# A change to a kernel

A Trainium2 kernel in raw Bass. Each change is traced through the code before it is run; then its result is given, and at the end why.

## The inputs

From the reference program:

~~~python
D_MODEL = 2048
BATCH = 1
SEQ = 256
DEPTH = 1
CONV_CH = 1024
CONV_K = 31
N_HEADS = 8
QK_NOPE = 128
QK_ROPE = 64
V_HEAD = 128
QK_HEAD = QK_NOPE + QK_ROPE
Q_LORA = 768
KV_LORA = 512
ATTN_CH = N_HEADS * V_HEAD
MIX_WIDTH = CONV_CH + ATTN_CH
IN_COLS = 2 * CONV_CH + Q_LORA + KV_LORA + QK_ROPE
ROPE_THETA = 10000.0
Q_BLOCK = 128
D_FF = ((8 * D_MODEL // 3 + 255) // 256) * 256
EPS = 1e-6
POOL_WIDTH = D_MODEL // 2
POOL_WINDOWS = (2, 4, 8, 16)
POOL_GROUP = POOL_WIDTH // len(POOL_WINDOWS)
LRU_WIDTH = D_MODEL // 2
LRU_HEADS = 8
LRU_HEAD_DIM = LRU_WIDTH // LRU_HEADS
CONV_WIDTH = 4
LRU_C = 8.0
MIX_WIDTH_2 = POOL_WIDTH + LRU_WIDTH
IN_PROJ_WIDTH = POOL_WIDTH + 2 * LRU_WIDTH
PEER_HEADS = 8
PEER_N_KEYS = 128
PEER_N_EXPERTS = PEER_N_KEYS * PEER_N_KEYS
PEER_D_KEY = 256
PEER_HALF = PEER_D_KEY // 2
PEER_TOPK = 16
PEER_CHUNK = 128
_drawn_inputs = setup_inputs
def setup_inputs(seed=0):
    out = dict(first_inputs(seed))
    for name, value in second_inputs(seed + 1).items():
        if name != "x":
            out[name + "_2"] = value
    return out
def setup_inputs(seed=0):
    import zlib
    import numpy as np
    out = dict(_drawn_inputs(seed))
    spreads = {}
    factors = {'conv_ln_b': 3.154,
     'norm1_g_2': 3.928,
     'pool_b_2': 7.617,
     'pool_scale_2': 18.987,
     'conv_b_2': 12.506,
     'gate_a_b_2': 64.0,
     'gate_x_b_2': 50.406,
     'norm2_g_2': 30.272,
     'norm_f_g_2': 7.851}
    for name, (base, spread) in spreads.items():
        noise = np.random.default_rng([zlib.crc32(name.encode()), seed]).standard_normal(out[name].shape)
        drawn = base * np.exp(spread * noise) if base else spread * noise
        out[name] = __import__('jax').numpy.asarray(drawn.astype(out[name].dtype))
    for name, factor in factors.items():
        out[name] = (out[name] * factor).astype(out[name].dtype)
    return out
~~~

## The kernel

This version passes the check below. Parts that the changes do not touch are left out, as marked.

~~~python
from contextlib import ExitStack
import numpy as np
import concourse.bass as bass
from concourse import mybir
ALU = mybir.AluOpType
ACT = mybir.ActivationFunctionType
AX = mybir.AxisListType
F32 = mybir.dt.float32
F32R = mybir.dt.float32r
I32 = mybir.dt.int32
U32 = mybir.dt.uint32
P = 128
S = 256
TT = S // P
D = 2048
DT = D // P
# ... lines 17 to 34 left out
PH = 8
NKEY = 128
TOPK = 16
HSLOTS = TT * TOPK
SLOTS = PH * HSLOTS
NEG = -3.0e38
HROWS = PH * TOPK
DENSE = 1024
GATHERED = D - DENSE
EARLY = 100
ADDED_ROWS = 114
PRODUCTS = TT * HROWS
def row_order():
    products = [("u", t, n, k) for t in range(TT) for n in range(PH) for k in range(TOPK)]
    sums = [("v", t, n, k) for t in range(TT) for n in range(PH) for k in range(TOPK)]
    order, taken, first = [], 0, 2 * TOPK
    for j, what in enumerate(products):
        order.append(what)
        if (j + 1 - first) * EARLY >= (taken + 1) * (PRODUCTS - first):
            order.append(sums[taken])
            taken += 1
# ... lines 56 to 62 stand in the diff
SCATTERED = ROW_AT["u", 1, 0, 8]
LATER = PRODUCTS + EARLY
ADDED_END = PRODUCTS + ADDED_ROWS
SUMMED_ROWS = PRODUCTS - ADDED_ROWS
ROWS_AT = {0: range(2), 2: range(2, 4), 8: range(4, 6), 20: range(6, 7), 24: range(7, 9), 31: range(9, 11), 37: range(11, 13),
           43: range(13, 17), SCATTERED: range(17, 18), LATER: range(18, 23)}
ROWS_LEFT = {SCATTERED: (4, 5, 6, 7, 8, 11, 12, 13, 14), LATER: range(18)}
ROWS_FREE = {2: 1, 8: 2, 20: 4, 24: 5, 31: 6, 37: 7, 43: PH}
ROWS_ALL = 23
ROWS_FROM = {}
ROWS_SIGNAL = [*range(18), *ROWS_LEFT[SCATTERED][0:5]]
def row_buffers():
    before, uses, count, plan = {}, {}, {}, []
    ring, base = [], 0
    for j, what in enumerate(ROW_ORDER):
        if j in ROWS_AT:
            turn = (j - base) % len(ring) if ring else 0
            kept = [b for b in [*ring[turn:], *ring[:turn]] if b not in ROWS_LEFT.get(j, ())]
            ring, base = [*ROWS_AT[j], *kept], j
        b = ring[(j - base) % len(ring)]
        signal = ROWS_SIGNAL[b]
        uses[signal] = uses.get(signal, 0) + 1
        user = row_user(*what)
        count[user] = count.get(user, 0) + 1
        plan.append((b, uses[signal], count[user], before.get(b, before.get(ROWS_FROM.get(b)))))
# ... lines 88 to 93 stand in the diff
    return min(SUMMED_ROWS, (m + 1) * SUMMED_ROWS // (NKEY - 6))
GROUP = 4
GROUPS = P // GROUP
TURNED = TOPK * (PH + 1)
def group_after(u, first):
    g, rest = divmod(u - first, 3)
    return g if rest == 0 and 0 <= g < GROUPS else None
RING = 4
TILE_HOMES = RING + 1
HIGHS = 3
UNIT = 2048
KU = 8
CG = 256
HCH = 16
CHUNKS = [(c, min(HCH, FT - c)) for c in range(0, FT, HCH)]
def unit_plan():
    seq = [("in1", 26, True), ("kraw", 1, False), ("ukv", HEADS // 2, False), ("uq", HEADS, False), ("out1", 16, True)]
    for j, (_, n) in enumerate(CHUNKS):
# ... lines 112 to 116 left out
    for name, n, split in seq:
        unit[name], piece[name], plain[name] = len(free), n_piece, n_plain
        for _ in range(n):
            loads.append({"uq": 4}.get(name, 1) + (loads[-RING] if len(loads) >= RING else 0))
            if split:
# ... lines 122 to 131 left out
NI = {name: n for n, (name, _) in enumerate(NORMS)}
WIDE = ("post", "ffn", "postf", "n1", "n2")
ADDED = ("post", "postf", "n2")
# ... lines 135 to 147 left out
    at, col = {}, 0
# ... lines 149 to 153 left out
def build(nc, A, out):
    PC, NPARAM = param_columns()
    with ExitStack() as ctx:
# ... lines 157 to 160 left out
        at = base
        for name, words in (("raw", RING * UNIT), ("whi", 4 * 1024), ("wlo", 4 * 1024), ("xhi", DT * S), ("xlo", DT * S),
                            ("res", DT * S), ("tmp", DT * S), ("mix", DT * S), ("arena", 10240), ("rest", 4736), ("spare", 960)):
            place[name] = at
            at += words * 4
        def sb(name, region, start, shape, dt=F32):
            return nc.alloc_sbuf_tensor_at(name, shape, dt, offset=place[region] + 4 * start)
# ... lines 168 to 185 left out
        small = keep("small", [P, 64])
        halfpi = keep("halfpi", [P, 1])
        expert = keep("expert", [P, SLOTS], I32)
        dots = keep("dots", [P, SLOTS])
# ... lines 190 to 205 left out
        conv_a = sb("conv_a", "arena", 0, [P, CT, S])
        conv_u = sb("conv_u", "arena", 2048, [P, CT, CPAD + S])
        q_lat = sb("q_lat", "arena", 4336, [P, QLT, S])
        kv_lat = sb("kv_lat", "arena", 5872, [P, KVT, S])
        k_raw = sb("k_raw", "arena", 6896, [P, S])
        sig = sb("sig", "arena", 7152, [P, 2, 2, S])
        sq_ln = sb("sq_ln", "arena", 2048, [P, CT, S])
        rot = sb("rot", "arena", 7152, [P, HEADS // 2, S])
        mean_b = sb("mean_b", "arena", 8176, [P, S])
        angle = sb("angle", "arena", 8432, [P, S])
        cosT = sb("cosT", "arena", 8688, [P, S])
        sinT = sb("sinT", "arena", 8944, [P, S])
        k_pe = sb("k_pe", "arena", 9200, [P, S])
# ... lines 219 to 221 left out
        v_tok = sb("v_tok", "xlo", 2048, [P, TT, HEADS * VH])
        h_split = sb("h_split", "arena", 0, [P, HCH, 2, S], F32R)
        hhi, hlo = h_split[:, :, 0, :], h_split[:, :, 1, :]
        silu = sb("silu", "arena", 2 * HCH * S, [P, 2, S])
        hid = sb("hid", "arena", 2 * HCH * S + 2 * S, [P, 2, S])
        LPAD = LCONV - 1
        p_u = sb("p_u", "arena", 0, [P, 8, WMAX + S])
        l_x = sb("l_x", "arena", 2176, [P, 8, LPAD + S])
        l_i = sb("l_i", "arena", 2176, [P, 8, S])
        l_gelu = sb("l_gelu", "arena", 4248, [P, 8, S])
        l_xc = sb("l_xc", "arena", 6296, [P, 8, S])
        win = sb("win", "arena", 8344, [P, WMAX + S])
        win2 = sb("win2", "arena", 8616, [P, WMAX + S])
        edge = sb("edge", "arena", 8888, [P, len(POOL_WINDOWS), WMAX])
        p_d = tmp[:, 0:8, :]
        l_m = tmp[:, 8:16, :]
# ... lines 238 to 243 stand in the diff
        homes = [("res", 0), ("res", D), ("tmp", D), ("arena", 2 * D), ("arena", 4 * D), ring[0]]
        homes += [("whi", 0), ("whi", D), ("wlo", 0), ("xlo", 0), ("xlo", D), ("wlo", D), ring[1]]
        homes += [ring[2], ring[3], ("mix", 0), ("mix", D), ("tmp", 0)]
        row = [sb(f"row{n}", region, start, [P, D]) for n, (region, start) in enumerate(homes)]
        homes = [*(("xhi", m * GATHERED) for m in range(4)), ("arena", 3 * D)]
        row += [sb(f"row{len(row) + n}", region, start, [P, GATHERED]) for n, (region, start) in enumerate(homes)]
        choice = sb("choice", "rest", choice_at, [P, TT, 2, HROWS])
        turned = sb("turned", "rest", turned_at, [P, 3, P])
        hot_homes = [("arena", 4 * D), ("arena", 4 * D + 2 * GROUP * NKEY), ("rest", sq_r_at)]
        hot_a = [sb(f"hot_a{m}", region, start, [P, GROUP, NKEY]) for m, (region, start) in enumerate(hot_homes)]
        hot_b = [sb(f"hot_b{m}", region, start + GROUP * NKEY, [P, GROUP, NKEY]) for m, (region, start) in enumerate(hot_homes)]
        HOTS = len(hot_homes)
        spread_all = sb("spread_all", "raw", 0, [P, TT, 5 * 16 * S])
        spread = [spread_all[:, t, 0:NKEY * P].rearrange("p (i c) -> p i c", i=NKEY) for t in range(TT)]
        tile_homes = [("arena", 2 * D), ("arena", 3 * D + DENSE), ("arena", 4 * D), ("arena", 4 * D + DENSE),
                      ("rest", choice_at)]
        high_homes = [("arena", 2 * D + DENSE), ("rest", choice_at + DENSE), ("rest", choice_at + 2 * DENSE)]
        v_tile = [sb(f"v_tile{m}", region, start, [P, DENSE]) for m, (region, start) in enumerate(tile_homes)]
        v_lo = [sb(f"v_lo{m}", region, start, [P, DENSE], F32R) for m, (region, start) in enumerate(tile_homes)]
        v_hi = [sb(f"v_hi{m}", region, start, [P, DENSE], F32R) for m, (region, start) in enumerate(high_homes)]
        spread_hi = sb("spread_hi", "spare", 0, [P, HIGHS, TT, P], F32R)
        low_homes = [("rest", 0), ("rest", TT * P), ("rest", choice_at + 3 * DENSE)]
        spread_lo = [sb(f"spread_lo{m}", region, start, [P, TT, P], F32R) for m, (region, start) in enumerate(low_homes)]
        gain_row = sb("gain_row", "raw", 2 * D, [P, D])
        gain_all = sb("gain_all", "raw", 3 * D, [P, D])
        scrap = sb("scrap", "raw", 0, [P, TT, D])
        diag = sb("diag", "rest", sq_sum_at, [P, 4, P])
        wq_homes = [("tmp", D), ("arena", 2 * D), ("arena", 4 * D), *ring, ("whi", 0), ("whi", D), ("wlo", 0)]
        wq_homes += [("xlo", 0), ("xlo", D), ("wlo", D), *ring[1:]]
        wq = [sb(f"wq{m}", region, start, [P, KU, 2, P]) for m, (region, start) in enumerate(wq_homes)]
        qh = sq_r
        sc = [sb(f"sc{t}", "xhi", t * 2 * PH * NKEY, [P, PH, 2, NKEY]) for t in range(TT)]
        work = sb("work", "spare", 0, [P, 2, NKEY])
# ... lines 277 to 289 left out
        def parts(pair):
            v = pl_all[:, pair * 1024:(pair + 1) * 1024].rearrange("p (f h s) -> p f h s", f=2, h=2)
# ... lines 292 to 312 left out
        sq_added = sem("sq_added")
# ... lines 314 to 371 left out
        lam_exp = sem("lam_exp")
# ... lines 373 to 384 left out
        wq_in += [s for s in [sem(f"wq_in{n}") for n in range(1, PH)] for _ in range(2)]
# ... lines 386 to 396 left out
        pool_step = sem("pool_step")
        row_signal = [sem(f"row_full{n}") for n in range(18)]
        row_full = [row_signal[ROWS_SIGNAL[n]] for n in range(ROWS_ALL)]
        dot_done = sem("dot_done")
        row_added = sem("row_added")
        row_summed = sem("row_summed")
        turned_done = sem("turned_done")
        turned_ready = sem("turned_ready")
        hot_ready = sem("hot_ready")
        hot_used = sem("hot_used")
        spread_ready = sem("spread_ready")
        tile_full = [*slot_full, x_in[0]]
        tile_hi, tile_lo = w_hi, w_lo
        spread_high, spread_low = x_hi, x_lo
        tile_used = sem("tile_used")
        dense_done = sem("dense_done")
# ... lines 413 to 419 stand in the diff
        fin_sq = sem("fin_sq")
        fin_inv = sem("fin_inv")
        fin_rstd = sem("fin_rstd")
        fin_out = sem("fin_out")
        stored = sem("stored")
        dve_step = sem("dve_step")
        const_step = sem("const_step")
        first_ready = const_step
        FIRST_READY = 4
        def landed(unit):
            return 16 * LOADS[unit]
        def tile_landed(m):
            n = m % TILE_HOMES
            earlier = max(LOADS[u] for u in range(len(LOADS)) if u % RING == n) if n < RING else 1
            return 16 * (earlier + m // TILE_HOMES + 1)
        def sq_count(n, t4):
            return sum(8 if m in WIDE else -(-k // 4) for m, k in NORMS[:n]) + t4 + 1
        def tiles_before(n):
            return sum(k for m, k in NORMS[:n] if m not in LATE)
# ... lines 439 to 456 left out
        def _(sp):
            for c in range(4):
                sp.dma_start(res[:, 4 * c:4 * c + 4, :], A["x"][:, 4 * c:4 * c + 4, :]).then_inc(x_in[c], 16)
            sp.dma_start(par[:], A["par"]).then_inc(par_in, 16)
            def slot_free(unit, i=None, step=0):
                if unit < RING:
                    return
                split, count = FREE[unit - RING]
                s = w_lo if split else plain_used
                if i is None:
                    sp.wait_ge(s, count)
                else:
                    sp.wait_ge(s, i * step + (count - step))
            def split_unit(unit, src, k=KU):
                dst = raw[:, unit % RING, 0:k * CG].rearrange("p (k c) -> p k c", k=k)
                sp.dma_start(dst, src).then_inc(slot_full[unit % RING], 16)
# ... lines 473 to 478 left out
            def groups(unit, n, parts, halves_first=False):
# ... lines 480 to 484 left out
                with sp.Fori(1, n) as i:
                    for j, (w, cols, step, k0, k) in enumerate(parts):
# ... lines 487 to 491 left out
            for u in range(UNIT0["kraw"] + 1):
                slot_free(u)
                sp.dma_start(raw[:, u % RING, :], A["w_in"][u]).then_inc(slot_full[u % RING], 16)
                if u == 3:
                    sp.dma_start(angle[:].bitcast(I32), A["positions"].broadcast_to([P, S])).then_inc(pos_in, 16)
            for n in range(HEADS // 2):
# ... lines 498 to 500 left out
                sp.dma_start(plain(u, KVT, c), block_of(A["w_ukv"], 0, KVT, n * c, c)).then_inc(slot_full[u % RING], 16)
            for m in range(HEADS):
# ... lines 503 to 505 left out
                for a in range(2):
                    for at, c, m in ((a * NOPE, 0, NOPE), (2 * NOPE + a * ROPE, NOPE, ROPE)):
                        src = block_of(A["w_uq"], half * QLT // 2, QLT // 2, (2 * n + a) * QK + c, m)
                        sp.dma_start(w[:, :, at:at + m], src).then_inc(slot_full[u % RING], 16)
            groups(UNIT0["out1"], 4, [(A["w_out"], j * CG, 2 * CG, 0, KU) for j in range(2)], True)
            for j, (t0, n) in enumerate(CHUNKS):
# ... lines 512 to 519 left out
            for n, w in enumerate(("gate_a_w_2", "gate_x_w_2")):
                u = UNIT0["gates"] + n
                slot_free(u)
                sp.dma_start(plain(u, 8, P), A[w][0].rearrange("h p c -> p h c")).then_inc(slot_full[u % RING], 16)
            for n in range(8, 12):
                if n == 11:
                    u = UNIT0["pool"]
                    slot_free(u)
                    sp.dma_start(plain(u, 4, 2, 2 * P), A["pool_w_2"][0].rearrange("g (k p) c -> p g k c", p=P))\
                        .then_inc(slot_full[u % RING], 16)
                group(in2_unit(n), A["w_in_2"], IN2_COLS[n])
            groups(UNIT0["out2"], 4, [(A["w_out_2"], j * CG, 2 * CG, 0, KU) for j in range(2)])
            sp.wait_ge(lru_y, 8)
            sp.dma_start(gain_d[:], A["norm2_g_2"].broadcast_to([P, D])).then_inc(zgain_in, 16)
            sp.wait_ge(pool_done, 4)
            sp.dma_start(keysT[:], A["peer_keys_2"]).then_inc(keys_in, 16)
            for m in range(15):
                if 3 <= m < 7:
                    slot_free(W0 + m - 3)
                elif m == 7:
                    sp.wait_ge(piece_used, PIECE0["out2"] + 32)
                elif m >= 13:
# ... lines 542 to 548 stand in the diff
                    sp.wait_ge(hot_used, TT * GROUPS)
                    sp.wait_ge(row_added, ADDED_ROWS)
                elif m >= TILE_HOMES:
                    sp.wait_ge(tile_used, m - TILE_HOMES + 1)
                if m == GAIN_AT:
                    sp.dma_start(gain_row[0:1, :], A["norm_f_g_2"].rearrange("(a n) -> a n", a=1)).then_inc(gain_in, 16)
                sp.dma_start(v_tile[m % TILE_HOMES][:], A["peer_v_dense"][m]).then_inc(tile_full[m % TILE_HOMES], 16)
            for t in range(TT):
                for q in range(4):
                    sp.wait_ge(fin_out, 4 * t + q + 1)
                    sp.dma_start(out[0, t * P:(t + 1) * P, q * 512:(q + 1) * 512], acc[:, t, q * 512:(q + 1) * 512])\
                        .then_inc(stored, 16)
            sp.wait_ge(stored, 4 * 16 * TT)
        @block.gpsimd
        def _(pool):
            steps = [0]
            def link(ins):
# ... lines 566 to 593 left out
            for m, name in enumerate(ADDED):
                sq = {"post": mix, "postf": mix}.get(name)
                n = sq_count(NI[name], -1)
                if m:
                    pool.wait_ge(norm_sum, NI[ADDED[m - 1]] + 1)
                pool.wait_ge(norm_sq, n + 2)
                a, b = (sq_r[:, 0], sq_r[:, 1]) if sq is None else (sq[:, 0:2, :], sq[:, 2:4, :])
                nc.gpsimd.tensor_tensor(sq_sum[:], a, b, ALU.add).then_inc(sq_added, 1)
                pool.wait_ge(sq_added, 6 * m + 1)
                with pool.Fori(1, 3) as i:
                    for j in range(2):
                        pool.wait_ge(norm_sq, i * 2 + (n + j + 1))
                        pool.sem_inc(pool_step, 1)
                        a = sq_r[:, j] if sq is None else two_tiles(sq, j, i)
                        nc.gpsimd.tensor_tensor(sq_sum[:], sq_sum[:], a, ALU.add).then_inc(sq_added, 1)
                        pool.wait_ge(sq_added, i * 2 + (6 * m + j))
                        pool.sem_inc(pool_step, 1)
                pool.wait_ge(norm_sq, n + 7)
# ... lines 612 to 617 stand in the diff
                    pool.wait_ge(sel_first, 1)
                elif (table == "u" and k == 0) or j == 8:
# ... lines 620 to 634 stand in the diff
            def norm_total(n, sq, t0=0, t1=None):
                tiles = NORMS[n][1]
                if n:
                    pe.wait_ge(norm_inv, n)
                for t in range(t0, t1 or tiles):
                    if t % 4 == 0:
                        pe.wait_ge(norm_sq, sq_count(n, t // 4))
                    last = mm(pnorm, ones[:], sq[:, t, :], start=(t == 0), stop=(t == tiles - 1))
                if (t1 or tiles) == tiles:
                    last.then_inc(norm_sum, 1)
            def wide_total(name):
                n = NI[name]
                pe.wait_ge(norm_inv, n)
                pe.wait_ge(sq_added, 6 * (ADDED.index(name) + 1))
                mm(pnorm, ones[:], sq_sum[:, 0, :], start=True, stop=False)
                mm(pnorm, ones[:], sq_sum[:, 1, :], start=False, stop=False)
                last = sq_r[:, 1] if name == "n2" else mix[:, 14:16, :]
# ... lines 652 to 720 left out
            def layer(piece, turns, ready, done=0, first=0, **k):
                with pe.Fori(first, turns) as i:
                    for j in range(2):
                        pe.wait_ge(ready, i * 2 + (done + j + 1))
# ... lines 725 to 749 left out
            def keys_values(n):
# ... lines 751 to 758 left out
                for tt in range(TT):
# ... lines 760 to 833 left out
            def pair(n, between):
# ... lines 835 to 857 left out
            pair(0, between_0)
            pair(1, between_1)
            pair(2, between_2)
            pair(3, between_3)
# ... lines 862 to 867 left out
            for c, (t0, n) in enumerate(CHUNKS):
# ... lines 869 to 933 left out
            def queries(n, halves=(0, 1), tokens=range(TT), done=wq_used):
                bank, cols, width = pl[n % 2], tokens[0] * P, len(tokens) * P
                for half in halves:
# ... lines 937 to 946 left out
                    if half == 1:
                        last.then_inc(done, 1)
            def peer_scores(n, tokens=range(TT)):
# ... lines 950 to 955 left out
                for t in tokens:
                    for half in range(2):
                        m = 2 * t + half
                        last = mm(pl[2 + n % 2][:, m * P:(m + 1) * P], qh[:, n % 2, half, t * P:(t + 1) * P],
                                  keysT[:, half * PH + n, :], start=True, stop=True)
# ... lines 961 to 981 left out
            for t in range(TT):
# ... lines 983 to 991 left out
            for n in range(2, PH):
# ... lines 993 to 995 left out
            peer_scores(PH - 1)
            def add_row(t, n, k):
                b, use, at, _ = ROW_PLAN[ROW_AT["v", t, n, k]]
                pe.wait_ge(diag_ready, at)
                pe.wait_ge(row_full[b], 16 * use)
                for c, width in ((1024, 512), (1536, 512)):
                    last = mm(pl_all[:, c:c + width], diag[:, (at - 1) % 4, :], row[b][:, c - DENSE:c - DENSE + width],
                              start=at == 1, stop=at == ADDED_ROWS, skip_group_check=True)
                last.then_inc(row_added, 1)
            def turn(t):
                pe.wait_ge(weight_ready, PH // 2 * (t + 1))
                if t:
                    pe.wait_ge(spread_ready, GROUPS)
                for m, src in enumerate((choice[:, t, 0, :], choice[:, t, 1, :], dots[:, t * HROWS:(t + 1) * HROWS])):
                    last = nc.tensor.transpose(pl[0][:, m * P:(m + 1) * P], src, ident[:])
                last.then_inc(turned_done, 1)
            def spread_group(t, g):
# ... lines 1013 to 1021 left out
                for c in range(GROUP):
                    last = mm(bank[:, c * NKEY:(c + 1) * NKEY], a[:, c, :], b[:, c, :], start=True, stop=True)
                last.then_inc(hot_used, 1)
            def dense(m):
                def part(weights, columns, first, final):
                    for t in range(TT):
                        for h in range(2):
                            last = mm(pg[2 * t + h], weights(t), columns[:, h * 512:(h + 1) * 512], start=(first and m == 0),
                                      stop=(final and m == NKEY - 1), skip_group_check=True)
# ... lines 1031 to 1047 left out
            pe.wait_ge(sc_ready, 2 * PH)
            u = 0
            for table, t, n, k in ROW_ORDER[:LATER]:
                if table == "v":
                    add_row(t, n, k)
                    continue
# ... lines 1054 to 1061 left out
            for g in range(GROUPS):
                spread_group(1, g)
                if (g + 1) * added // GROUPS > g * added // GROUPS:
                    add_row(*ROW_ORDER[LATER + g * added // GROUPS][1:])
            pe.wait_ge(spread_ready, TT * GROUPS)
            for m in range(NKEY):
# ... lines 1068 to 1070 left out
            pe.wait_ge(tile_used, NKEY)
            pe.sem_inc(dense_done, 1)
        @block.scalar
        def _(act):
            activation = nc.scalar.activation
            def copy(o, i):
                return nc.scalar.activation(o, i, ACT.Copy)
# ... lines 1078 to 1091 left out
            def weights_hi(unit, piece, k=KU, i=None, step=0, halves=(0, 1), after=None, parts=(0, 1)):
                for half in halves:
# ... lines 1094 to 1096 left out
                    for f in parts:
                        n = piece + 2 * half + f
                        if after:
                            act.wait_ge(hi_used, after)
# ... lines 1101 to 1103 left out
            def input_hi(ready, gain, unit, piece, after):
                def square(t):
                    activation(tmp[:, t:t + 2, :], res[:, t:t + 2, :], ACT.Square).then_inc(norm_sq, 1)
                for t in range(0, DT, 2):
                    if t >= 12:
                        weights_hi(unit, piece, halves=(0,), after=after, parts=(t // 2 - 6,))
                    act.wait_ge(ready, t // 2 + 1)
                    activation(xhi[:, t, :], res[:, t, :], ACT.Copy, scale=col(gain, t))
                    activation(xhi[:, t + 1, :], res[:, t + 1, :], ACT.Copy, scale=col(gain, t + 1)).then_inc(x_hi, 1)
                    if t < 12:
                        square(t)
                weights_hi(unit, piece, halves=(1,), after=after, parts=(0,))
                square(12)
                square(14)
                weights_hi(unit, piece, halves=(1,), after=after, parts=(1,))
# ... lines 1119 to 1122 left out
            for f in range(8, DT):
                activation(mix[:, f, :], res[:, f, :], ACT.Copy, scale=col("pre_mix_norm", f)).then_inc(x_gain, 1)
# ... lines 1125 to 1132 left out
            def in1_out(g):
                act.wait_ge(piece_used, PIECE0["in1"] + 4 * (g + 1))
                a, b = PAIRS[g % 2]
                if g < 8:
                    j = g // 2
                    if g % 2 == 0:
                        dst, fn = conv_a[:, 2 * j:2 * j + 2, :], ACT.Copy
# ... lines 1140 to 1143 left out
                else:
                    j = g - 8
                    dst, fn = (kv_lat[:, 2 * j:2 * j + 2, :] if j < 2 else q_lat[:, 2 * j - 4:2 * j - 2, :]), ACT.Copy
# ... lines 1147 to 1149 left out
            for g in range(1, len(IN1_COLS)):
                weights_hi(UNIT0["in1"] + 2 * g, PIECE0["in1"] + 4 * g)
                in1_out(g - 1)
                if g == 2:
                    act.wait_ge(freq_done, 1)
                    copy(small[:, 32:33], pg[0][:, 0:1]).then_inc(freq_read, 1)
# ... lines 1156 to 1188 left out
            def exponentials(hd):
# ... lines 1190 to 1194 left out
                activation(prob[:, b:b + P], score[:, b:b + P], ACT.Exp, bias=small[:, m:m + 1],
                           accum_out=small[:, m + 2:m + 3]).then_inc(exp_ready, 1)
                activation(prob[:, b + P:b + 3 * P], score[:, b + P:b + 3 * P], ACT.Exp, bias=small[:, m + 1:m + 2],
                           accum_out=small[:, m + 3:m + 4]).then_inc(exp_ready, 1)
# ... lines 1199 to 1259 left out
            def gains(a, name, norm, g, i=None):
                done = sq_count(NI[norm], g)
                act.wait_ge(norm_sq, done if i is None else i * 2 + done)
                for f in range(2):
# ... lines 1264 to 1269 left out
                    last = activation(d, d, ACT.Copy, scale=gain)
                last.then_inc(gained, 1)
            def layer(name, turns, copied, ready, src, sq, next_weights):
                u, n = UNIT0[name], PIECE0[name]
                def out(g, i=None):
                    done = n + 6 if g == 0 and i is None else n + 4 * (g + 1)
                    act.wait_ge(piece_used, done if i is None else i * 8 + done)
# ... lines 1277 to 1293 left out
            for c, (t0, n) in enumerate(CHUNKS):
                u, pc = UNIT0[f"gu{c}"], PIECE0[f"gu{c}"]
                def gate_out(i=None):
                    done = pc + 6 if i is None and c == 0 else pc + 4
                    act.wait_ge(piece_used, done if i is None else i * 8 + done)
# ... lines 1299 to 1333 left out
                after = f"gu{c + 1}" if c + 1 < len(CHUNKS) else "in2a"
                weights_hi(UNIT0[after], PIECE0[after])
# ... lines 1336 to 1339 left out
            activation(small[:, 0:8], small[:, 0:8], ACT.Exp, scale=-1.0).then_inc(lam_exp, 1)
# ... lines 1341 to 1360 left out
            for hd in range(8):
                activation(l_m[:, hd, :], l_r[:, hd, :], ACT.Tanh, scale=small[:, 16 + hd:17 + hd]).then_inc(decay, 1)
            act.wait_ge(decay, 8)
            for hd in range(8):
                activation(l_r[:, hd, :], l_r[:, hd, :], ACT.Exp, scale=small[:, 8 + hd:9 + hd]).then_inc(decay, 1)
# ... lines 1366 to 1380 left out
            def query_squares(g, i=None):
                act.wait_ge(z_scaled, g + 1 if i is None else i * 2 + (g + 1))
                if g >= 2 or i is not None:
                    k = 6 * ADDED.index("n2") + g - 2
                    act.wait_ge(sq_added, max(k, 6 * ADDED.index("n2") + 1) if i is None else i * 2 + k)
# ... lines 1386 to 1399 left out
            def late_query_weights(m):
                nc.scalar.dma_start(wq[m][:].rearrange("p k f c -> p (k f c)"), A["peer_wq_2"][m]).then_inc(wq_in[m], 16)
            def query_copy(n, tokens=range(TT), done=wq_used, ready=wq_ready):
                act.wait_ge(done, 1 if done is q0_done else n + 1)
                if n >= 2:
                    act.wait_ge(sc_done, n)
                c = slice(tokens[0] * P, (tokens[-1] + 1) * P)
                copy(qh[:, n % 2, :, c], pl[n % 2].rearrange("p (f s) -> p f s", f=2)[:, :, c]).then_inc(ready, 1)
            def score_copy(n, tokens=range(TT)):
                act.wait_ge(sc_done, 1 if n == 0 and tokens[0] == 0 else n + 2)
                bank = four(pl[2 + n % 2])
                for t in tokens:
                    copy(sc[t][:, n], bank[:, 2 * t:2 * t + 2]).then_inc(sc_ready, 1)
            def gate_exp(t, n):
                act.wait_ge(sel_max, t * PH + n + 1)
                at = t * HROWS + n * TOPK
# ... lines 1416 to 1422 stand in the diff
                at = ROW_PLAN[ROW_AT["v", t, n, k]][2]
                if k <= 1:
                    act.wait_ge(weight_ready, t * PH // 2 + n // 2 + 1)
                if at > 4:
                    act.wait_ge(row_added, at - 4)
                c = t * HROWS + n * TOPK + k
                activation(diag[:, (at - 1) % 4, :], ident[:], ACT.Copy, scale=dots[:, c:c + 1]).then_inc(diag_ready, 1)
            def final_root(t):
                act.wait_ge(fin_inv, t + 1)
                activation(small[:, 36 + t:37 + t], small[:, 34 + t:35 + t], ACT.Sqrt).then_inc(fin_rstd, 1)
            query_copy(0, (0,), q0_done, q0_ready)
            score_copy(0, (0,))
            act.wait_ge(rstd_T, 1)
            copy(small[:, 56:56 + TT], pl[3][:, 0:TT * P].rearrange("p (t c) -> p t c", t=TT)[:, :, 0]).then_inc(rstd_tok, 1)
            for m in range(8):
                act.wait_ge(tok_T, m + 1)
                t, f4 = m // 4, m % 4
                copy(acc[:, t, f4 * 512:(f4 + 1) * 512], pg[f4] if t == 0 else pl[3 - m % 2]).then_inc(tok_r, 1)
# ... lines 1441 to 1445 left out
            for n in range(3, PH):
# ... lines 1447 to 1455 left out
            score_copy(PH - 1)
            def turned_copy(t):
                act.wait_ge(turned_done, t + 1)
                copy(turned[:], pl[0][:, 0:3 * P].rearrange("p (m c) -> p m c", m=3)).then_inc(turned_ready, 1)
            def spread_copy(t, g):
                act.wait_ge(hot_used, t * GROUPS + g + 1)
                bank = pg[g % 3] if t else pl[g % 2]
                copy(spread[t][:, :, g * GROUP:(g + 1) * GROUP].rearrange("p i c -> p c i"),
                     bank[:].rearrange("p (c i) -> p c i", c=GROUP)).then_inc(spread_ready, 1)
            def first_keys(g):
                if g >= HOTS:
                    act.wait_ge(hot_used, g - HOTS + 1)
                a = hot_a[g % HOTS]
                for c in range(GROUP):
                    token = g * GROUP + c
                    last = activation(a[:, c, :], iota[:], ACT.Abs, scale=-1.0, bias=turned[:, 0, token:token + 1])
# ... lines 1472 to 1479 stand in the diff
                i = u // TOPK
                if k == 0 and i % 2 == 0 and i >= 4:
                    gelu_dots(i // 2 - 1)
                if k == 9 and 2 <= i + 1 < 2 * PH:
                    gate_exp(*divmod(i + 1, PH))
                if u == TURNED:
                    turned_copy(0)
                    act.wait_ge(turned_ready, 1)
                    act.wait_ge(row_added, sum(ROW_ORDER[j][0] == "v" for j in range(SCATTERED)))
                    first_keys(0)
                g = group_after(u, TURNED + 8)
                if g is not None:
                    if g + 1 < GROUPS:
                        first_keys(g + 1)
                    spread_copy(0, g)
                u += 1
# ... lines 1496 to 1502 left out
            gelu_dots(PH - 1)
            for j in range(2):
                weight_matrix(*ROW_ORDER[LATER + j][1:])
            turned_copy(1)
            added = ADDED_ROWS - EARLY
            for g in range(GROUPS):
                at = g * added // GROUPS
                if (g + 1) * added // GROUPS > at and at + 2 < added:
                    weight_matrix(*ROW_ORDER[LATER + at + 2][1:])
# ... lines 1512 to 1514 left out
            act.wait_ge(spread_ready, TT * GROUPS)
            high_weights(0)
            activation(small[:, 60:61], halfpi[:], ACT.Sqrt)
            def square(t, c, at):
                activation(scrap[:, t, c], acc[:, t, c], ACT.Square, accum_out=small[:, at:at + 1]).then_inc(fin_sq, 1)
            act.wait_ge(hot_used, TT * GROUPS)
            act.wait_ge(row_added, ADDED_ROWS)
            for m in range(1, NKEY):
                high_tile(m)
                high_weights(m)
                if m == NKEY // 2:
                    act.wait_ge(sums_ready, 1)
                    square(0, slice(DENSE, D), 41)
# ... lines 1528 to 1532 left out
            square(1, slice(DENSE, D), 43)
            for t in range(TT):
                act.wait_ge(y_ready, t + 1)
                square(t, slice(0, DENSE), 40 + 2 * t)
            for t in range(TT):
                final_root(t)
        @block.vector
        def _(dve):
# ... lines 1541 to 1600 left out
            norm_scale(NI["x"], D)
# ... lines 1602 to 1625 left out
            def trig():
# ... lines 1627 to 1629 left out
                link(V.tensor_scalar(a_, c_, small[:, 32:33], None, ALU.mult))
# ... lines 1631 to 1674 left out
            def head_scores(hd):
# ... lines 1676 to 1685 left out
                V.tensor_reduce(small[:, 48:49], score[:, b:b + P], AX.X, ALU.max)
                link(V.tensor_reduce(small[:, 49:50], score[:, b + P:b + 3 * P], AX.X, ALU.max))
                V.tensor_scalar(small[:, m:m + 2], small[:, 48:50], -1.0, None, ALU.mult).then_inc(s_max, 1)
            def normalise(hd):
# ... lines 1690 to 1693 left out
                link(V.reciprocal(small[:, r:r + 2], small[:, m:m + 2]))
                link(V.tensor_scalar(prob[:, b:b + P], prob[:, b:b + P], small[:, r:r + 1], None, ALU.mult))
                V.tensor_scalar(prob[:, b + P:b + 3 * P], prob[:, b + P:b + 3 * P], small[:, r + 1:r + 2], None, ALU.mult)\
# ... lines 1697 to 1761 left out
            def residual(n, ready, next_gain, name, unit, piece, turn):
                dve.wait_ge(gained, 8 * turn)
                norm_scale(n, D)
# ... lines 1765 to 1785 left out
            for c, (t0, n) in enumerate(CHUNKS):
# ... lines 1787 to 1818 left out
                if c == 0:
                    norm_scale(NI["ffn"], D)
# ... lines 1821 to 1853 left out
            V.scalar_tensor_tensor(small[:, 0:8], lam, -1.0, lam, ALU.mult, ALU.max).then_inc(lam_abs, 1)
            V.memset(p_u[:, :, 0:WMAX], 0.0)
            V.memset(l_x[:, :, 0:LPAD], 0.0)
            for g, w in enumerate(POOL_WINDOWS):
# ... lines 1858 to 1871 left out
            norm_scale(NI["n1"], D)
            in2_out(0)
            dve.wait_ge(lam_exp, 1)
            y, s8, s2, ser = small[:, 0:8], small[:, 24:32], small[:, 16:24], small[:, 8:16]
# ... lines 1876 to 1976 left out
            norm_scale(NI["n2"], D)
# ... lines 1978 to 2000 left out
            def choose(t, n):
# ... lines 2002 to 2005 left out
                at = t * HROWS + n * TOPK
# ... lines 2007 to 2022 left out
                V.scalar_tensor_tensor(expert[:, at:at + TOPK], first, float(NKEY), second, ALU.mult, ALU.add).then_inc(sel_ready, 1)
                dve.wait_ge(sel_ready, t * PH + n + 1)
            def product(t, n, k):
                b, use, _, _ = ROW_PLAN[ROW_AT["u", t, n, k]]
                at = t * HROWS + n * TOPK + k
                dve.wait_ge(row_full[b], 16 * use)
                V.tensor_tensor_reduce(row[b][:], row[b][:], z_tok[:], 1.0, 0.0, ALU.mult, ALU.add, dots[:, at:at + 1])\
                    .then_inc(dot_done, 1)
            def sum_row(t, n, k):
                b, use, count, _ = ROW_PLAN[ROW_AT["v", t, n, k]]
                at = t * HROWS + n * TOPK + k
                dve.wait_ge(row_full[b], 16 * use)
                if t == 0 and at == ADDED_ROWS:
                    dve.wait_ge(row_added, ADDED_ROWS)
                if count > 1:
                    dve.wait_ge(row_summed, count - 1)
                a = pl_all[:, 0:GATHERED] if t else pl_all[:, DENSE:]
                if (t, n, k) == (1, 0, 0):
                    V.tensor_scalar(a, row[b][:, 0:GATHERED], dots[:, at:at + 1], None, ALU.mult).then_inc(row_summed, 1)
                else:
                    V.scalar_tensor_tensor(a, row[b][:, 0:GATHERED], dots[:, at:at + 1], a, ALU.mult, ALU.add).then_inc(row_summed, 1)
            def add_sums(t):
                dve.wait_ge(row_summed, SUMMED_ROWS if t else HROWS - ADDED_ROWS)
                a = acc[:, t, DENSE:]
                V.tensor_tensor(a, a, pl_all[:, 0:GATHERED] if t else pl_all[:, DENSE:], ALU.add).then_inc(sums_ready, 1)
            def hot_group(t, g):
                n = t * GROUPS + g
                if n == 0:
                    dve.wait_ge(row_added, sum(ROW_ORDER[j][0] == "v" for j in range(SCATTERED)))
# ... lines 2052 to 2056 left out
                full = [P, GROUP, NKEY]
# ... lines 2058 to 2065 left out
            def add_dense(t):
                dve.wait_ge(dense_done, 1)
                a = acc[:, t, 0:DENSE]
                V.tensor_tensor(a, a, pg_all[:, t * 1024:t * 1024 + DENSE], ALU.add).then_inc(y_ready, 1)
            def row_weights(pair):
                first = pair * 2 * TOPK
                s2 = small[:, 8 * (pair % 2):8 * (pair % 2) + 2]
                g3 = gate[:, first:first + 2 * TOPK].rearrange("p (s k) -> p s k", k=TOPK)
                dve.wait_ge(sel_exp, 2 * pair + 2)
# ... lines 2075 to 2077 left out
                dve.wait_ge(act_ready, pair + 1)
                w = slice(first, first + 2 * TOPK)
                V.tensor_tensor(dots[:, w], gate[:, w], dots[:, w], ALU.mult).then_inc(weight_ready, 1)
            def final_scale(t):
                total = small[:, 34 + t:35 + t]
                link(V.tensor_tensor(total, small[:, 40 + 2 * t:41 + 2 * t], small[:, 41 + 2 * t:42 + 2 * t], ALU.add))
                link(V.tensor_scalar(total, total, 1.0 / D, EPS, ALU.mult, ALU.add))
                V.reciprocal(small[:, 34 + t:35 + t], small[:, 34 + t:35 + t]).then_inc(fin_inv, 1)
            def final_rows(t):
                dve.wait_ge(gain_copied, 5)
                dve.wait_ge(fin_rstd, t + 1)
                for q in range(4):
                    c = slice(q * 512, (q + 1) * 512)
                    V.scalar_tensor_tensor(acc[:, t, c], acc[:, t, c], small[:, 36 + t:37 + t], gain_all[:, c], ALU.mult, ALU.mult)\
                        .then_inc(fin_out, 1)
            def experts(n_first, n_last, halves, done):
# ... lines 2094 to 2109 left out
                V.scalar_tensor_tensor(expert[:, m], choice[:, 0, 0, m], float(NKEY), choice[:, 0, 1, m], ALU.mult, ALU.add)\
                    .then_inc(done, 1)
# ... lines 2112 to 2114 left out
            link(V.match_replace(cand2[:], ctop[:, 0:8], cand[:], NEG))
            experts(0, 8, [work[:, m, :].rearrange("p (k j) -> p k j", k=8) for m in range(2)], sel_first)
            link(V.max(ctop[:, 8:16], cand2[:]))
            link(V.max_index(cpos[:, 8:16], ctop[:, 8:16], cand2[:]))
            V.tensor_tensor(gate[:, 0:TOPK], ctop[:], ctop[:, 0:1].broadcast_to([P, TOPK]), ALU.subtract).then_inc(sel_max, 1)
            experts(8, 16, [work[:, m, :].rearrange("p (k j) -> p k j", k=8) for m in range(2)], sel_ready)
            dve.wait_ge(sel_ready, 1)
            dve.wait_ge(rstd_tok, 1)
            dve.wait_ge(zgain_in, 16)
            dve.wait_ge(tok_r, 4)
            V.scalar_tensor_tensor(z_tok[:], z_tok[:], small[:, 56:57], gain_d[:], ALU.mult, ALU.mult).then_inc(z_ready, 1)
            dve.wait_ge(z_ready, 1)
            for i in range(2 * PH):
                t, n = divmod(i, PH)
                if i == PH:
                    dve.wait_ge(tok_r, 8)
                    dve.wait_ge(dot_done, HROWS)
# ... lines 2132 to 2139 stand in the diff
                        best_keys(*divmod(i + 1, PH))
                    if k == (6 if i else 10) and i + 1 < 2 * PH:
                        choose(*divmod(i + 1, PH))
                    g = group_after(i * TOPK + k, TURNED + 4)
                    if g is not None:
                        hot_group(0, g)
            row_weights(PH - 1)
            dve.wait_ge(weight_ready, PH)
            for g in range(GROUPS):
                hot_group(1, g)
            def low_tile(m):
                dve.wait_ge(tile_hi, PIECES + m + 1)
                V.tensor_tensor(v_lo[m % TILE_HOMES][:], v_tile[m % TILE_HOMES][:], v_hi[m % HIGHS][:].bitcast(F32), ALU.subtract)\
                    .then_inc(tile_lo, 1)
            def low_weights(m):
                dve.wait_ge(spread_high, INPUTS + m + 1)
                c = slice(m * P, (m + 1) * P)
# ... lines 2157 to 2159 left out
            for m in range(NKEY):
                low_tile(m)
                low_weights(m)
                for table, t, n, k in ROW_ORDER[ADDED_END + r:ADDED_END + rows_by(m)]:
# ... lines 2164 to 2168 left out
            for t in range(TT):
                add_dense(t)
            for t in range(TT):
# ... lines 2172 to 2178 left out
def laid_out(inputs):
# ... lines 2180 to 2191 left out
    a["peer_wq_2"] = np.stack([block(w, m % 2 * KU, KU, m // 2 * CG, CG).reshape(P, UNIT) for m in range(2 * PH)])
    a["peer_keys_2"] = np.concatenate([a[name][0].transpose(2, 0, 1) for name in ("peer_keys1_2", "peer_keys2_2")], 1)
    v = a["peer_v_2"][0]
    a["peer_v_dense"] = v[:, 0:DENSE].reshape(NKEY, NKEY, DENSE).transpose(1, 0, 2)
    a["peer_v_rows"] = v[:, DENSE:]
    return a
def kernel(**inputs):
# ... lines 2199 to 2207 left out
    out = nc.dram_tensor("out", (1, S, D), F32, kind="ExternalOutput").ap()
# ... lines 2209 to 2211 left out
~~~

## The check

Each version is built for the chip and then run in the instruction-level simulator with its race detector on. The run must end, and the outputs must be finite and agree with the reference within bounds. A version can fail by a data race, a semaphore race, a deadlock, NaN or inf, wrong values, a read of memory that it has not written, or a refusal by the build. The simulator fills memory that was never written with NaN and refuses most reads of bytes that still belong to an earlier tile.

## Change 1, to the kernel above

~~~diff
--- before.py
+++ after.py
@@ -56,7 +56,7 @@
     return order + sums[taken:]
 def row_user(table, t, n, k):
     if table == "u":
-        return "dot"
+        return "split" if t and k % 4 == 1 else "dot"
     return "add" if t * HROWS + n * TOPK + k < ADDED_ROWS else "sum"
 ROW_ORDER = row_order()
 ROW_AT = {what: j for j, what in enumerate(ROW_ORDER)}
@@ -88,6 +88,11 @@
         before[b] = (user, count[user])
     return plan
 ROW_PLAN = row_buffers()
+SHARED = PH * TOPK // 4
+def dots_by(heads):
+    return [sum(row_user("u", *divmod(n, PH), k) == user for n in range(heads) for k in range(TOPK)) for user in ("dot", "split")]
+def shared_row(j, after):
+    return [r for r, what in enumerate(ROW_ORDER) if row_user(*what) == "split" and min(r + after, LATER + 3) == j]
 GAIN_AT = 80
 GAIN_TILES = (100, 102, 106, 108)
 def rows_by(m):
@@ -238,6 +243,7 @@
         l_r = mix[:, 8:16, :]
         acc = sb("acc", "arena", 0, [P, TT, D])
         keysT = sb("keysT", "tmp", 0, [P, 2 * PH, NKEY])
+        z_copy = sb("z_copy", "arena", TT * D + 2 * PH * NKEY, [P, D])
         gain_d = sb("gain_d", "arena", TT * D + 2 * PH * NKEY, [P, D])
         W0 = UNIT0["out2"] + 16
         ring = [("raw", (W0 + m) % RING * UNIT) for m in range(4)]
@@ -413,7 +419,9 @@
         sums_ready = sem("sums_ready")
         diag_ready = sem("diag_ready")
         y_ready = sem("y_ready")
-        used_by = {"dot": dot_done, "add": row_added, "sum": row_summed}
+        shared_done, SHARED_DONE = lam_exp, 1
+        shared_ready, SHARED_READY = sq_added, 6 * len(ADDED)
+        used_by = {"split": shared_done, "dot": dot_done, "add": row_added, "sum": row_summed}
         act_ready = sem("act_ready")
         weight_ready = sem("weight_ready")
         z_ready = sem("z_ready")
@@ -542,7 +550,8 @@
                     sp.wait_ge(wq_used, 3)
                 sp.dma_start(wq[m][:].rearrange("p k f c -> p (k f c)"), A["peer_wq_2"][m]).then_inc(wq_in[m], 16)
             sp.wait_ge(sel_ready, TT * PH)
-            sp.wait_ge(dot_done, PRODUCTS)
+            sp.wait_ge(dot_done, PRODUCTS - SHARED)
+            sp.wait_ge(shared_done, SHARED_DONE + SHARED)
             sp.wait_ge(row_added, EARLY)
             for m in range(NKEY):
                 if m == 2:
@@ -612,6 +621,12 @@
                 a = sq_r[:, 0] if sq is None else two_tiles(sq, 6)
                 nc.gpsimd.tensor_tensor(sq_sum[:], sq_sum[:], a, ALU.add).then_inc(sq_added, 1)
             assert steps[0] == FIRST_READY
+            def shared_product(r):
+                b, use, count, _ = ROW_PLAN[r]
+                if count == 1:
+                    pool.wait_ge(z_ready, 3)
+                pool.wait_ge(row_full[b], 16 * use)
+                nc.gpsimd.tensor_tensor(row[b][:], row[b][:], z_copy[:], ALU.mult).then_inc(shared_ready, 1)
             for j, (table, t, n, k) in enumerate(ROW_ORDER):
                 b, _, _, before = ROW_PLAN[j]
                 if j == 0:
@@ -620,15 +635,19 @@
                     pool.wait_ge(sel_ready, t * PH + n + 1)
                 if j == 0:
                     pool.wait_ge(tok_r, 8)
+                if j == LATER + 4:
+                    pool.wait_ge(shared_ready, SHARED_READY + SHARED)
                 if j in ROWS_FREE:
                     pool.wait_ge(wq_used, ROWS_FREE[j])
                 if before:
                     user, count = before
-                    pool.wait_ge(used_by[user], count)
+                    pool.wait_ge(used_by[user], count + (SHARED_DONE if user == "split" else 0))
                 at = t * HROWS + n * TOPK + k
                 dst, rows = (row[b][:], A["peer_u_2"][0]) if table == "u" else (row[b][:, 0:GATHERED], A["peer_v_rows"])
                 nc.gpsimd.indirect_dma_start(dst, None, rows, bass.IndirectOffsetOnAxis(ap=expert[:, at:at + 1], axis=0))\
                     .then_inc(row_full[b], 16)
+                for r in shared_row(j, 6):
+                    shared_product(r)
         @block.tensor
         def _(pe):
             mm = nc.tensor.matmul
@@ -1416,7 +1435,10 @@
                 g = gate[:, at:at + TOPK]
                 activation(g, g, ACT.Exp, scale=small[:, 56 + t:57 + t]).then_inc(sel_exp, 1)
             def gelu_dots(pair):
-                act.wait_ge(dot_done, (pair + 1) * 2 * TOPK)
+                done, shared = dots_by(2 * pair + 2)
+                act.wait_ge(dot_done, done)
+                if shared:
+                    act.wait_ge(shared_done, SHARED_DONE + shared)
                 d = dots[:, pair * 2 * TOPK:(pair + 1) * 2 * TOPK]
                 activation(d, d, ACT.Gelu_apprx_tanh).then_inc(act_ready, 1)
             def weight_matrix(t, n, k):
@@ -1472,8 +1494,18 @@
                 last.then_inc(first_ready, 1)
                 act.wait_ge(first_ready, FIRST_READY + 2 * g + 1)
                 activation(a[:], a[:], ACT.Relu, scale=-1.0, bias=ones[:, 0:1]).then_inc(first_ready, 1)
+            def shared_sum(r):
+                b, _, count, _ = ROW_PLAN[r]
+                _, t, n, k = ROW_ORDER[r]
+                at = t * HROWS + n * TOPK + k
+                act.wait_ge(shared_ready, SHARED_READY + count)
+                activation(row[b][:], row[b][:], ACT.Copy, accum_out=dots[:, at:at + 1]).then_inc(shared_done, 1)
             u = 0
-            for table, t, n, k in ROW_ORDER[:LATER]:
+            for j, (table, t, n, k) in enumerate(ROW_ORDER[:LATER + 4]):
+                for r in shared_row(j, 3):
+                    shared_sum(r)
+                if j >= LATER:
+                    continue
                 if table == "v":
                     weight_matrix(t, n, k)
                     continue
@@ -2132,8 +2164,11 @@
                     V.scalar_tensor_tensor(z_tok[:], acc[:, 1, :], small[:, 57:58], gain_d[:], ALU.mult, ALU.mult)\
                         .then_inc(z_ready, 1)
                     dve.wait_ge(z_ready, 2)
+                    V.scalar_tensor_tensor(z_copy[:], acc[:, 1, :], small[:, 57:58], gain_d[:], ALU.mult, ALU.mult)\
+                        .then_inc(z_ready, 1)
                 for k in range(TOPK):
-                    product(t, n, k)
+                    if row_user("u", t, n, k) == "dot":
+                        product(t, n, k)
                     if k == 1 and i % 2 == 0 and i:
                         row_weights(i // 2 - 1)
                     if k == (3 if i else 8) and i + 1 < 2 * PH:
~~~

### Trace

**1. Hunks.**
- `row_user`: t=1 rows with k%4==1 become "split".
- `SHARED`=32, `dots_by`, `shared_row` are added.
- `z_copy` sits at arena word 6144, the address of `gain_d`.
- `shared_done`=`lam_exp` (base 1); `shared_ready`=`sq_added` (base 18); `used_by` gains "split".
- SP waits `dot_done` 224 and `shared_done` 33.
- Pool gets `shared_product`, a wait at j==LATER+4, an offset on the reuse wait, and a call six rows late.
- ACT: `gelu_dots` waits on two counts; `shared_sum` runs three rows late; the loop reaches LATER+3.
- DVE: a second scaled write into `z_copy`; `product` skips split rows.

**2. Counts.** Heads 8 to 15 have k=1,5,9,13, so 4×8=32 split rows equals `SHARED`. Dot rows are 128+96=224, equal to `PRODUCTS - SHARED`. `dots_by(10)` gives 128+24=152 and 8, and `dots_by(16)` gives 224 and 32. For heads in t=0 shared is 0, so no extra wait is issued. DVE's `dot_done, HROWS` at i==8 still means the 128 rows of t=0.

**3. Reused semaphores.** Does an old wait meet a new increment? `lam_exp` gets one ACT increment and DVE waits for 1; new increments start much later on ACT. `sq_added` per name is 1+2×2+1=6, hence 18 for three names, and no printed wait exceeds 18. New increments come from the same Pool stream after those 18. The first `shared_product` follows `z_ready` 3, which lies downstream of the old consumers. Thresholds are monotone: count c of 1..32 maps to 18+c and 1+c.

**4. `z_copy` over `gain_d`.** Three writes need checking. The t=1 `z_tok` write reads `gain_d` and raises `z_ready` to 2; `dve.wait_ge(z_ready, 2)` precedes the `z_copy` write. That write reads `gain_d` at exactly the address it writes, element for element, and no later printed line reads `gain_d`. Arena words 6144..8191 are next touched by row 22 (6144..7167) and `v_tile` 1 (7168..8191). Rows 3 and 4 (4096..6143 and 8192..10239) stay clear of it.

Row 22 is the fifth row of the ring at LATER, and `ROWS_LEFT[LATER]` drops all of 0..17. Its gather is j=LATER+4=360, where Pool waits `sq_added` 18+32=50, all products complete. The SP tile loads follow `shared_done` 33, which implies the same through ACT. Both overwrites are ordered after the last read.

**5. Is `z_copy` written before its first read?** At count==1 Pool waits `z_ready` 3, a count reached only with the `z_copy` write. DVE reaches it once t=0 products end, whose gathers Pool issued earlier. Later products follow on the same queue.

**6. Positions by hand.** A product of index q sits at q + floor((q−32)·100/224) once sums begin. (1,0,1): 129+43=172. (1,0,5): 133+45=178. SCATTERED: 136+46=182. (1,7,13): 253+98=351. LATER=356. The last Pool product runs at j=357 and the last ACT sum at j=354, both before 360; the min with 359 never binds.

**7. Buffers before SCATTERED.** Building the ring up to j=43 gives 13,14,15,16,4,9,10,5,0,7,8,11,12,1,2,3,6. Row 172 is slot 129%17=10, buffer 8; row 178 is slot 16, buffer 6. Buffers 6 and 8 lie in `whi` and `wlo`, which `spread[0]` later covers. Could a DVE hot write hit them? The hot buffers are in arena 8192 upward and `sq_r`, so no. `spread[0]` is written by ACT after its own sums of rows 172 and 178, and each sum waited for Pool's product. Between them stand u==144's waits and `hot_used`, and the Trainium skill gives ScalarE a strict FIFO queue.

**8. Reuse after SCATTERED.** The ring is 17,16,9,10,0,1,2,3,15, length 9. Gather j waits for the user of row j−9. A split row r needs Pool's product after gather r+6 and ACT's sum at r+3, and reuse comes at r+9 or later. Pool therefore has issued the product before it waits `shared_done` count+1. `row_full` of that buffer cannot rise again before Pool's own wait on it, because the next gather follows `shared_done`.

**9. Deadlock between ACT and Pool?** ACT at iteration r+3 waits for Pool to pass gather r+6, which needs users of rows up to r−3. Split ones had sums at r or earlier. Added rows had `weight_matrix` before r+3. Dot rows depend on DVE.

DVE's `hot_group(0, g+1)` at u=TURNED+7+3g presumably waits on earlier groups, while ACT issues `first_keys(g+1)` at TURNED+8+3g; any such wait is in lines left out. Even so, ACT's stall at that point asks for rows six positions back, and DVE has passed those. At r=351 ACT waits for gather 357; gathers 356 and 357 use fresh rows 18 and 19. No cycle closes.

**10. `gelu_dots` order.** The last split of a pair is k=13 of the odd head, its sum at r+3. The gelu stands three products later, so at r+3 or more, and `shared_row` runs at the top of the iteration. Head 15's sum (354) precedes `gelu_dots(PH - 1)`. DVE `row_weights` at k=1 waits `act_ready`, which needs only earlier heads, so skipping the product there loses nothing.

**11. The two-engine dot product.** Pool multiplies two fp32 SBUF operands in place, no PSUM. ACT waits `shared_ready`, copies in place and accumulates into its own `dots` column; DVE writes other columns. `accum_out` with no preset is already used with Exp and Square. Both `dot_done` and `shared_done` precede the gelu read. The fp32 sum equals the DVE form up to rounding.

**12. Signals of rows 18..22.** They reuse signals of buffers 4..8. `uses[signal]` continues each count, and those buffers' readers finished around SCATTERED. Closed by `ROWS_SIGNAL` and the counting in `row_buffers`.

**13. Left-out lines.** Waits on `dot_done` in 1054–1061, 1496–1514 or 2052–2065 cannot be seen, and nothing is assumed of them.

**14. Weighing.** No fault was found. The riskiest access is the row 22 gather over `z_copy`; `pool.wait_ge(shared_ready, SHARED_READY + SHARED)` at LATER+4 closes it, with SP's `shared_done` wait for the upper half. A pass is expected.

Verdict before the run: it passes the check (chance of passing: 83 in 100).

### Result

The version passed the check. It also gave the right result on a Trainium2 chip.

## Why change 1 passed

A near version failed with a data race:

~~~text
RaceCondition: Single-core race (core 0)
WRITE(row22_127) without proper synchronization with prior op READ(z_copy_103) which is Pool instruction #585, but this WRITE is only synchronized with Pool instructions through #578. The current op is SDMA packets on SWDGE queue 0 (qPoolDynamic) engines 0,1,2,3,4,5,6,7,8,9,10,11,12,13,14,15 (#360 on engine 0).
Prior Instruction I-2845 :  PL TensorTensor wait:S[row_full3]>=528 out=[dt.float32@row3_108_set:[[2048, 128], [1, 2048]]] in=[dt.float32@row3_108_set:[[2048, 128], [1, 2048]], dt.float32@z_copy_103_set:[[2048, 128], [1, 2048]]] op=AluOpType.mult  update:S[sq_added]++1
[cut]
~~~

From that version to this one:

~~~diff
--- before.py
+++ after.py
@@ -636,4 +636,6 @@
                 if j == 0:
                     pool.wait_ge(tok_r, 8)
+                if j == LATER + 4:
+                    pool.wait_ge(shared_ready, SHARED_READY + SHARED)
                 if j in ROWS_FREE:
                     pool.wait_ge(wq_used, ROWS_FREE[j])
~~~

The weak spot is the reuse of `z_copy`. It starts at arena word `TT * D + 2 * PH * NKEY` = 6144, where row 22 (`("arena", 3 * D)`) also starts. Row 22 is first used at j = 360 and `ROWS_FROM` is empty, so its plan entry has no earlier user and the generic `if before:` wait is skipped.

The last split row, (1, 7, 13), sits at 351 on buffer 3, and Pool issues its product after gather 357. Gathers 358 and 359 go to fresh rows 20 and 21. Without another wait, only Pool's issue order separates that product from gather 360.

The near version's message names that pair: the write of row22 against the `z_copy` read by the multiply on row3. Pool was covered only through #578, likely the product of row 345, whose `shared_done` gather 354 waits for. The lines that differ are `if j == LATER + 4:` and `pool.wait_ge(shared_ready, SHARED_READY + SHARED)`. They hold the gather until count 18 + 32 = 50, when every product is complete.

The deciding rule comes from the message, and the Trainium skill's GPSIMD page agrees: an instruction's completion gates what waits on its semaphore, not the next Pool instruction. For the tile over words 7168 to 8191, SP waits `SHARED_DONE + SHARED` = 33.

The trace in hindsight. The forecast was right. Step 4 decided it: it placed row 22 on `z_copy`, found gather 360 and closed the overwrite with the wait for 50. Step 6 supplied positions 351 and 357, and they recount; the ring of step 8 puts row 351 on buffer 3, as the message shows.

Step 9 rested on a guess, `presumably waits`, about lines left out of `hot_group`; step 13 set aside left-out waits on `dot_done`. The pass does not show those lines; it shows only that nothing in them broke the run in the simulator, and the chip result was right too.

To carry over. When a new buffer that Pool reads shares bytes with a DMA destination used for the first time, look for a wait on the completion of the last Pool read. A buffer plan that tracks only earlier users of the same row gives none, and issue order on the queue does not replace it.
